# A change to a kernel

A Trainium2 kernel in Tile. Each change is traced through the code before it is run; then its result is given, and at the end why.

## The reference

~~~python
import math
import jax, jax.numpy as jnp
from jax import lax
import numpy as np
D_MODEL = 1024
BATCH = 1
SEQ = 512
DEPTH = 1
HEAD_DIM = 64
SWA_HEADS = 8
SWA_KV_HEADS = 2
SWA_GROUP = SWA_HEADS // SWA_KV_HEADS
WINDOW = 128
DIFF_HEADS = 4
DIFF_VDIM = 2 * HEAD_DIM
BLOCK = 128
D_FF = 2816
CONV_WIDTH = 3
RMS_EPS = 1e-6
NEG_INF = -1e30
SWA_Q = SWA_HEADS * HEAD_DIM
SWA_KV = SWA_KV_HEADS * HEAD_DIM
DIFF_QK = DIFF_HEADS * 2 * HEAD_DIM
DIFF_V = DIFF_HEADS * DIFF_VDIM
IN_COLS = SWA_Q + 2 * SWA_KV + 2 * DIFF_QK + DIFF_V + 2 * D_MODEL
kernel_name = "hybrid_swa_sink_diffattn_alibi_convffn_adaln"
def _rmsnorm(x, g):
    xf = x.astype(jnp.float32)
    y = xf * lax.rsqrt(jnp.mean(xf * xf, axis=-1, keepdims=True) + RMS_EPS)
    return (y * g.astype(jnp.float32)).astype(x.dtype)
def _alibi_slopes(n):
    return jnp.array([2.0 ** (-8.0 * (i + 1) / n) for i in range(n)], dtype=jnp.float32)
def _sliding_window_attention(q, k, v, sinks, slopes):
    b, s, _, d = q.shape
    nb = s // BLOCK
    qb = q.reshape(b, nb, BLOCK, SWA_KV_HEADS, SWA_GROUP, d)
    def with_prev(t):
        tb = t.reshape(b, nb, BLOCK, SWA_KV_HEADS, d)
        prev = jnp.concatenate([jnp.zeros_like(tb[:, :1]), tb[:, :-1]], axis=1)
        return jnp.concatenate([prev, tb], axis=2)
    kb, vb = with_prev(k), with_prev(v)
    scores = jnp.einsum('bnqkgd,bnskd->bnkgqs', qb, kb).astype(jnp.float32) * (d ** -0.5)
    qi = jnp.arange(BLOCK)[:, None]
    kj = jnp.arange(2 * BLOCK)[None, :]
    delta = qi + BLOCK - kj
    key_pos = jnp.arange(nb)[:, None, None] * BLOCK - BLOCK + kj[None]
    valid = (delta >= 0) & (delta < WINDOW) & (key_pos >= 0)
    bias = -slopes[:, :, None, None] * delta.astype(jnp.float32)
    scores = jnp.where(valid[None, :, None, None], scores + bias, NEG_INF)
    sink = jnp.broadcast_to(sinks.astype(jnp.float32).reshape(SWA_KV_HEADS, SWA_GROUP, 1, 1),
                            scores.shape[:-1] + (1,))
    probs = jax.nn.softmax(jnp.concatenate([scores, sink], axis=-1), axis=-1)[..., :-1]
    out = jnp.einsum('bnkgqs,bnskd->bnqkgd', probs.astype(v.dtype), vb)
    return out.reshape(b, s, SWA_HEADS * d)
def _diff_attention(q, k, v, lam, lam_init, subln_g, slopes):
    b, s = q.shape[:2]
    nb = s // BLOCK
    qb = jnp.moveaxis(q.reshape(b, nb, BLOCK, DIFF_HEADS, 2, HEAD_DIM), 1, 0)
    key_pos = jnp.arange(s)
    scale = HEAD_DIM ** -0.5
    def block_fn(args):
        qblk, n = args
        scores = jnp.einsum('bqhmd,bshmd->bhmqs', qblk, k).astype(jnp.float32) * scale
        q_pos = n * BLOCK + jnp.arange(BLOCK)
        delta = q_pos[:, None] - key_pos[None, :]
        scores = scores - slopes[:, None, None, None] * delta.astype(jnp.float32)
        scores = jnp.where(delta >= 0, scores, NEG_INF)
        p = jax.nn.softmax(scores, axis=-1)
        a = p[:, :, 0] - lam * p[:, :, 1]
        return jnp.einsum('bhqs,bshe->bqhe', a.astype(v.dtype), v)
    out = lax.map(block_fn, (qb, jnp.arange(nb)))
    out = jnp.moveaxis(out, 0, 1).reshape(b, s, DIFF_HEADS, DIFF_VDIM)
    out = _rmsnorm(out, subln_g) * (1.0 - lam_init)
    return out.reshape(b, s, DIFF_V)
def _conv_ffn(h, w_up, conv_w, conv_b, w_down):
    u = h @ w_up
    a, g = jnp.split(u, 2, axis=-1)
    s = a.shape[1]
    ap = jnp.pad(a, ((0, 0), (CONV_WIDTH - 1, 0), (0, 0)))
    a = ap[:, 0:s] * conv_w[0] + ap[:, 1:s + 1] * conv_w[1] + ap[:, 2:s + 2] * conv_w[2] + conv_b
    return (jax.nn.gelu(a, approximate=False) * g) @ w_down
def setup_inputs(seed: int = 0) -> dict:
    key = jax.random.key(seed)
    ks = jax.random.split(key, 20)
    nrm = lambda k, shape, s: jax.random.normal(k, shape, jnp.float32) * s
    D = D_MODEL
    return {
        "x": nrm(ks[0], (BATCH, SEQ, D), 1.0),
        "c": nrm(ks[1], (BATCH, D), 1.0),
        "w_ada": nrm(ks[2], (DEPTH, D, 6 * D), 0.5 * D ** -0.5),
        "b_ada": nrm(ks[3], (DEPTH, 6 * D), 0.02),
        "norm1_g": 1.0 + nrm(ks[4], (DEPTH, D), 0.02),
        "w_in": nrm(ks[5], (DEPTH, D, IN_COLS), D ** -0.5),
        "swa_sinks": nrm(ks[6], (DEPTH, SWA_HEADS), 1.0),
        "diff_lambda": nrm(ks[7], (DEPTH, 4, HEAD_DIM), 0.1),
        "diff_subln_g": 1.0 + nrm(ks[8], (DEPTH, DIFF_VDIM), 0.02),
        "w_branch_swa": nrm(ks[9], (DEPTH, SWA_Q, D), SWA_Q ** -0.5),
        "w_branch_diff": nrm(ks[10], (DEPTH, DIFF_V, D), DIFF_V ** -0.5),
        "w_out": nrm(ks[11], (DEPTH, D, D), D ** -0.5),
        "norm2_g": 1.0 + nrm(ks[12], (DEPTH, D), 0.02),
        "w_up": nrm(ks[13], (DEPTH, D, 2 * D_FF), D ** -0.5),
        "conv_w": nrm(ks[14], (DEPTH, CONV_WIDTH, D_FF), CONV_WIDTH ** -0.5),
        "conv_b": nrm(ks[15], (DEPTH, D_FF), 0.02),
        "w_down": nrm(ks[16], (DEPTH, D_FF, D), D_FF ** -0.5),
        "final_g": 1.0 + nrm(ks[17], (D,), 0.02),
    }
def reference(x, c, w_ada, b_ada, norm1_g, w_in, swa_sinks, diff_lambda, diff_subln_g,
              w_branch_swa, w_branch_diff, w_out, norm2_g, w_up, conv_w, conv_b, w_down, final_g):
    b, s, _ = x.shape
    sizes = [SWA_Q, SWA_KV, SWA_KV, DIFF_QK, DIFF_QK, DIFF_V, D_MODEL, D_MODEL]
    points = [int(p) for p in np.cumsum(sizes)[:-1]]
    slopes_swa = _alibi_slopes(SWA_HEADS).reshape(SWA_KV_HEADS, SWA_GROUP)
    slopes_diff = _alibi_slopes(DIFF_HEADS)
    cs = jax.nn.silu(c)
    for l in range(DEPTH):
        mod = cs @ w_ada[l] + b_ada[l]
        shift1, scale1, gate1, shift2, scale2, gate2 = [m[:, None, :] for m in jnp.split(mod, 6, axis=-1)]
        h = _rmsnorm(x, norm1_g[l]) * (1.0 + scale1) + shift1
        proj = h @ w_in[l]
        qa, ka, va, qd, kd, vd, ga, gd = jnp.split(proj, points, axis=-1)
        out_a = _sliding_window_attention(
            qa.reshape(b, s, SWA_HEADS, HEAD_DIM),
            ka.reshape(b, s, SWA_KV_HEADS, HEAD_DIM),
            va.reshape(b, s, SWA_KV_HEADS, HEAD_DIM),
            swa_sinks[l], slopes_swa)
        lam_init = 0.8 - 0.6 * math.exp(-0.3 * l)
        lp = diff_lambda[l].astype(jnp.float32)
        lam = jnp.exp(jnp.sum(lp[0] * lp[1])) - jnp.exp(jnp.sum(lp[2] * lp[3])) + lam_init
        out_d = _diff_attention(
            qd.reshape(b, s, DIFF_HEADS, 2, HEAD_DIM),
            kd.reshape(b, s, DIFF_HEADS, 2, HEAD_DIM),
            vd.reshape(b, s, DIFF_HEADS, DIFF_VDIM),
            lam, lam_init, diff_subln_g[l], slopes_diff)
        merged = (jax.nn.sigmoid(ga) * (out_a @ w_branch_swa[l])
                  + jax.nn.sigmoid(gd) * (out_d @ w_branch_diff[l]))
        x = x + gate1 * (merged @ w_out[l])
        h2 = _rmsnorm(x, norm2_g[l]) * (1.0 + scale2) + shift2
        x = x + gate2 * _conv_ffn(h2, w_up[l], conv_w[l], conv_b[l], w_down[l])
    return _rmsnorm(x, final_g)
_drawn_inputs = setup_inputs
def setup_inputs(seed=0):
    import zlib
    import numpy as np
    out = dict(_drawn_inputs(seed))
    spreads = {}
    factors = {'norm1_g': 8.0,
     'swa_sinks': 100.505,
     'diff_lambda': 3.973,
     'diff_subln_g': 27.309,
     'norm2_g': 8.0,
     'conv_b': 22.233,
     'final_g': 24.826}
    for name, (base, spread) in spreads.items():
        noise = np.random.default_rng([zlib.crc32(name.encode()), seed]).standard_normal(out[name].shape)
        drawn = base * np.exp(spread * noise) if base else spread * noise
        out[name] = __import__('jax').numpy.asarray(drawn.astype(out[name].dtype))
    for name, factor in factors.items():
        out[name] = (out[name] * factor).astype(out[name].dtype)
    return out
~~~

## The kernel

This version passes the check below. Parts that the changes do not touch are left out, as marked.

~~~python
from contextlib import ExitStack
import concourse.bass as bass
import concourse.tile as tile
from concourse import mybir
from concourse.masks import make_identity
from concourse._compat import with_exitstack
F32 = mybir.dt.float32
F32R = mybir.dt.float32r
AF = mybir.ActivationFunctionType
ALU = mybir.AluOpType
PSUM = bass.MemoryType.PSUM
P = 128
D = 1024
S = 512
KT = D // P
NT = S // P
DFF = 2816
FT = DFF // P
EPS = 1e-6
NEG = -1e30
LAM_INIT = 0.2
SWA_PAIRS = 4
DIFF_HEADS = 4
WB = 3
HP = 100000
ST = 6
ADA_EVERY = 8
ADA_EASY = 20
ADA_START = 4
STAT_LAG = 10
NORM_LAG = 16
SWA_FILL = (2, 2, 5, 2, 2, 2, 2, 3)
DIFF_FILL = (3, 2, 4, 2)
NCOL = 161
TILE_QA, TILE_QD, TILE_KD, TILE_GA, TILE_GD = -2, 2, 6, 10, 18
@with_exitstack
def kernel_body(
    ctx: ExitStack,
    tc: tile.TileContext,
# ... lines 40 to 45 stand in the diff
    swa_sinks: bass.AP,
    diff_lambda: bass.AP,
    w_branch_swa: bass.AP,
    w_branch_diff: bass.AP,
    w_out: bass.AP,
    w_up: bass.AP,
    w_down: bass.AP,
    final_g: bass.AP,
    out: bass.AP,
):
# ... lines 56 to 58 left out
    def pool(name, bufs=1, space=None, stack=ctx):
        kw = {} if space is None else {"space": space}
        return stack.enter_context(tc.tile_pool(name=name, bufs=bufs, reuse_waits="tile", **kw))
    cpool = pool("const")
# ... lines 63 to 65 left out
    def bank(tag, bufs, shape, name, dt=F32):
# ... lines 67 to 71 left out
    def tbank(name, shape=(P, S)):
        return bank("t", 2, list(shape), name)
# ... lines 74 to 82 left out
    def split(hi, lo, src):
        nc.scalar.copy(hi, src)
        nc.vector.tensor_sub(lo, src, hi.bitcast(F32))
# ... lines 86 to 92 left out
                nc.tensor.matmul(o, lhs[a], rhs[b], start=start, stop=stop)
    ident = cpool.tile([P, P], F32, name="ident")
    make_identity(nc, ident)
    ones = cpool.tile([P, P], F32, name="ones")
    nc.gpsimd.memset(ones, 1.0)
    warm = cpool.tile([P, 1], F32, name="warm")
    nc.vector.memset(warm, 0.0)
# ... lines 100 to 107 stand in the diff
    blate, n1g, n2g = cols[:, 24:56], cols[:, 56:64], cols[:, 64:72]
    cv, sublnc = cols[:, 72:160], cols[:, 160:161]
    sink = cpool.tile([P, 8], F32, name="sink")
    lamv = cpool.tile([P, 4, 64], F32, name="lamv")
    def rstd_start(ssq, n, d, wpool, plus=None):
        ms = wpool.tile([P, n], F32, tag="rs_a", bufs=3, name="ms")
        if plus is None:
            nc.vector.tensor_scalar(ms, ssq, 1.0 / d, EPS, ALU.mult, ALU.add)
        else:
            nc.vector.scalar_tensor_tensor(ms, ssq, 1.0 / d, plus, ALU.mult, ALU.add)
        r0 = wpool.tile([P, n], F32, tag="rs_c", bufs=3, name="r0")
        nc.gpsimd.tensor_tensor(r0, ms, mhalf[:, :n], ALU.pow)
        return ms, r0
    def rstd_end(dst, ms, r0, n, wpool):
        t = wpool.tile([P, n], F32, tag="rs_b", bufs=3, name="rt")
        if n == 1:
            nc.vector.scalar_tensor_tensor(t, r0, r0, ms, ALU.mult, ALU.mult)
        else:
            nc.vector.tensor_mul(t, r0, r0)
            nc.vector.tensor_mul(t, t, ms)
        nc.vector.scalar_tensor_tensor(dst, t, -3.0, r0, ALU.add, ALU.mult)
    def rstd_m2(dst, ssq, n, d, wpool, plus=None):
        rstd_end(dst, *rstd_start(ssq, n, d, wpool, plus), n, wpool)
# ... lines 131 to 134 left out
    hTh, hTl = parts_of("h"), parts_of("l")
    p1 = ExitStack()
    pp = pool("p1", stack=p1)
    xT = big.tile([P, KT // 2, 2 * S], F32, tag="qa", name="xT")
    adaw, w0, wts = {}, {}, {}
    def load_ada(k):
        if k % 4 < 2:
            adaw[k] = big.tile([P, 2, D], F32, tag=("outh", "outl")[k % 4], name=f"adaw{k}")
# ... lines 143 to 149 stand in the diff
    def x_of(k):
# ... lines 151 to 158 stand in the diff
        load_w0(k)
    nc.sync.dma_start(sink, swa_sinks[0].partition_broadcast(P))
    nc.sync.dma_start(
        lamv.rearrange("p a b -> p (a b)"), diff_lambda[0].rearrange("a b -> (a b)").partition_broadcast(P)
    )
    acc = [sbank("aka"), sbank("aqa0"), sbank("aqa1"), fbank("av0"), fbank("av1"), vbank("ava"), tbank("av2"), tbank("av3")]
    FEATURES = {0: 0, 5: 1, 1: 2, 2: 3}
    TOKENS = {3: 0, 4: 1, 6: 2, 7: 3}
    man = ExitStack()
    man.enter_context(tc.manual_schedule(engines={nc.vector.engine, nc.scalar.engine, nc.tensor.engine, nc.gpsimd.engine}))
# ... lines 169 to 175 stand in the diff
    nc.vector.reciprocal(cs, cs)
    nc.vector.tensor_mul(cs, cs, ccol)
    csb = big.tile([P, D], F32, tag="row", name="csb")
    for hf in range(2):
        for k in range(4):
# ... lines 181 to 243 stand in the diff
        w, h = ((0, 0), (1, 0), (0, 1))[p]
        start, stop = k == 0 and p == 0, k == KT - 1 and p == 2
        ht = (hTh, hTl)[h][k]
        if i in FEATURES:
            c = FEATURES[i] * P
            nc.tensor.matmul(acc[i], wts[k][w][:, c : c + P], ht, start=start, stop=stop)
        else:
            t = TOKENS[i] * P
# ... lines 252 to 258 stand in the diff
                product(k, i, 0)
        elif part == 1:
# ... lines 261 to 268 stand in the diff
    for k in range(KT):
        n = k + 1
        mm_k(k, 0)
        if n < KT:
            split_hi(n)
# ... lines 274 to 281 stand in the diff
            h_low(n)
        mm_k(k, 2)
    qsc = cpool.tile([P, 4], F32, name="qsc")
    for i in range(4):
        nc.gpsimd.memset(qsc[0:64, i : i + 1], 2.0 ** (i - 2))
        nc.gpsimd.memset(qsc[64:128, i : i + 1], 2.0 ** (i + 2))
    dsw = cpool.tile([P, 256], F32, name="dsw")
# ... lines 289 to 291 left out
    ddf = cpool.tile([P, 512], F32, name="ddf")
# ... lines 293 to 298 left out
    at = ExitStack()
# ... lines 300 to 303 left out
    def evac(hi, lo, src, scale=None):
        if scale is None:
            nc.scalar.copy(hi, src)
            nc.vector.tensor_sub(lo, src, hi.bitcast(F32))
        else:
            nc.scalar.activation(hi, src, AF.Copy, scale=scale)
            nc.vector.scalar_tensor_tensor(lo, src, scale, hi.bitcast(F32), ALU.mult, ALU.subtract)
    def evac_q(i):
        evac(qa[:, i, 0], qa[:, i, 1], acc6[i], qsc[:, i : i + 1])
    evac(ka[:, 0], ka[:, 1], acc[0])
    evac(qa[:, 0, 0], qa[:, 0, 1], acc[1], qsc[:, 0:1])
    vv = [big.tile([P, DIFF_HEADS, S], F32R, tag=f"vv{g}", name=f"vv{g}") for g in "hl"]
    vaT = big.tile([P, S], F32, tag="sq2", name="vaT")
    def keep_v(i):
        t = TOKENS[i] * P
        evac(*(v[:, :, t : t + P] for v in vv), acc[i].rearrange("p (h d) -> p h d", d=P))
    keep_v(3)
    evac(qa[:, 1, 0], qa[:, 1, 1], acc[2], qsc[:, 1:2])
    keep_v(4)
    nc.scalar.copy(vaT, acc[5])
    keep_v(6)
    keep_v(7)
    def turn_va():
        pv = tbank("pva")
        for t in range(NT):
            nc.tensor.transpose(pv[:, t * P : (t + 1) * P], vaT[:, t * P : (t + 1) * P], ident)
        pv3 = pv.rearrange("p (t d) -> p t d", t=NT)
        for a, cc in ((0, 0), (64, 192)):
            evac(va[:, 0, :, cc : cc + 64], va[:, 1, :, cc : cc + 64], pv3[:, :, a : a + 64])
    with tc.issue_after(tiles[KT - 1, 0].ins):
        nsink = cpool.tile([P, 8], F32, name="nsink")
        nc.vector.tensor_scalar_mul(nsink, sink, -1.0)
    def load_tile(n, name):
        r = raw_tile([P, KT, P], name)
        nc.sync.dma_start(r, w_tiles[n])
        return split_pair(r, [P, KT, P], name)
    man = ExitStack()
    man.enter_context(tc.manual_schedule(engines={nc.tensor.engine}))
    units, loaded, later = [], [], []
    current, tick = [], [0]
    def prefetch(most=2):
        while units and len(loaded) < most:
            load, run = units.pop(0)
            loaded.append((load(), run))
    def fill(n):
        for _ in range(n):
            if not current:
                prefetch(2 if tick[0] else 1)
                if loaded:
                    wts, run = loaded.pop(0)
                    current.append(run(wts))
                    if tick[0]:
                        prefetch()
            if tick[0] in (2, 7):
                prefetch(1 if tick[0] == 2 else 2)
            if current:
                try:
                    next(current[0])
                except StopIteration:
                    current.clear()
# ... lines 364 to 369 left out
            if tick[0] >= ADA_START and tick[0] % ADA_EVERY == 0:
                next(ada, None)
    def after(n, fn):
        later.append([n, fn])
    def steps(o, wts, rhs, nk, k0=0, cl=slice(0, P)):
# ... lines 375 to 379 left out
    hT = (hTh, hTl)
    class Pair:
        pass
    def swa_scores(i, n0):
        if n0 == 0:
            c = pairs[i] = Pair()
            c.mx, c.nm, c.lsum, c.es = (
                ap.tile([P, 2, NT], F32, tag=t, bufs=2, name=f"{t}{i}") for t in ("mx", "nm", "lsum", "es")
            )
            c.sb = [ap.tile([P, 2, P], F32, tag="st0", bufs=2, name=f"st{i}_0")]
            c.sb += [ap.tile([P, 2, 256], F32, tag="st", bufs=ST, name=f"st{i}_{n}") for n in range(1, NT)]
# ... lines 391 to 393 left out
        for n in (n0, n0 + 1):
            w = P if n == 0 else 2 * P
            k0 = max(0, n - 1) * P
            qs, ks = slice(n * P, (n + 1) * P), slice(k0, k0 + w)
# ... lines 398 to 413 left out
    def swa_softmax(i):
        with tc.high_priority(offset=HP):
            c = pairs[i]
            for j in range(2):
# ... lines 418 to 420 left out
                nc.scalar.activation(c.es[:, j], c.nm[:, j], AF.Exp, bias=sink[:, h : h + 1])
                for n in range(NT):
                    w = P if n == 0 else 2 * P
                    nc.scalar.activation(
                        c.sb[n][:, j, :w], c.sb[n][:, j, :w], AF.Exp, bias=c.nm[:, j, n : n + 1], scale=slope,
# ... lines 426 to 429 left out
                for n in range(NT):
                    w = P if n == 0 else 2 * P
                    nc.vector.tensor_scalar_mul(c.sb[n][:, j, :w], c.sb[n][:, j, :w], c.lsum[:, j, n : n + 1])
    def swa_transpose(i, j):
# ... lines 434 to 436 left out
        for b in range(2):
            wb = 512 if b == 0 else 384
            tp = tbank(f"tp{i}_{j}_{b}")
            for m in range(wb // P):
                kb, n = 2 * b + m // 2, 2 * b + m // 2 + m % 2
                off = (kb - max(0, n - 1)) * P
                nc.tensor.transpose(tp[:, m * P : (m + 1) * P], c.sb[n][:, j, off : off + P], ident)
# ... lines 444 to 446 left out
    def swa_values(i):
        o = vbank(f"oa{i}")
        for j in range(2):
            ph, pl = pairs[i].pT[j]
            vs = slice(P * j, P * j + P)
# ... lines 452 to 461 left out
    def add_q(i):
        def q(wts):
            o = fbank(f"pqa{i}")
            yield from steps(o, wts, hT, KT)
            evac(qa[:, i, 0], qa[:, i, 1], o, qsc[:, i : i + 1])
        units.append((lambda: load_tile(TILE_QA + i, f"wqa{i}"), q))
    def add_head(h):
        def q(wts):
            t = heads[h] = ap.tile([P, 4, S], F32R, tag="qk", bufs=2, name=f"qk{h}")
            o = fbank(f"pq{h}")
            yield from steps(o, wts, hT, KT)
            evac(t[:, 0], t[:, 1], o, 2.0 ** (2 * h - 1))
        def k(wts):
            t = heads[h]
            o = fbank(f"pk{h}")
            yield from steps(o, wts, hT, KT)
            evac(t[:, 2], t[:, 3], o)
        for run, n in ((q, TILE_QD), (k, TILE_KD)):
            units.append((lambda n=n: load_tile(n + h, f"w{n}_{h}"), run))
    AW = 384
    def diff_scores(*ss):
        ops = []
        for s in ss:
            h, n = divmod(s, NT)
# ... lines 486 to 499 left out
        for s, sps, w in ops:
            h, n = divmod(s, NT)
# ... lines 502 to 511 left out
    def diff_softmax(s):
        with tc.high_priority(offset=HP):
            h, n = divmod(s, NT)
# ... lines 515 to 518 left out
            for m in range(2):
                nc.scalar.activation(
                    pm[m], pm[m], AF.Exp, bias=mx[:, m : m + 1], scale=slope, accum_out=lsum[:, m : m + 1]
# ... lines 522 to 527 left out
    def diff_transpose(s):
        h, n = divmod(s, NT)
        if n == 0:
            aTs[h] = [ap.tile([P, 1664], F32R, tag=g, bufs=2, name=f"{g}{h}") for g in ("aTh", "aTl")]
        tp = tbank(f"td{h}_{n}")
        for k in range(n + 1):
            nc.tensor.transpose(tp[:, k * P : (k + 1) * P], probs[s][:, k * P : (k + 1) * P], ident)
# ... lines 535 to 537 left out
    def diff_values(h):
        aTh, aTl = aTs[h]
        o = vbank(f"od{h}")
        for k in range(NT):
            q0 = k * P
            mm3(
                o[:, q0:], vv[0][:, h, k * P : (k + 1) * P], vv[1][:, h, k * P : (k + 1) * P],
                aTh[:, k * AW + q0 : k * AW + 512], aTl[:, k * AW + q0 : k * AW + 512],
                k == 0, k == NT - 1,
            )
        sq = big.tile([P, S], F32, tag="sq2", name=f"sq{h}")
        of = big.tile([P, S], F32, tag=("kvA", "kvB")[h % 2], name=f"of{h}")
        nc.scalar.activation(sq, o, AF.Square)
        nc.scalar.activation(of, o, AF.Copy, scale=sublnc)
        def stats():
            pss = tbank(f"pss{h}", (P, NT))
            for n in range(NT):
                nc.tensor.matmul(pss[:, n : n + 1], sq[:, n * P : (n + 1) * P], ones[:, 0:1], start=True, stop=True)
            rs = ap.tile([P, NT], F32, tag="drs", bufs=2, name=f"drs{h}")
            rstd_m2(rs, pss, NT, P, ap)
            def spread():
                rb = tbank(f"rb{h}")
                for n in range(NT):
                    nc.tensor.transpose(rb[:, n * P : (n + 1) * P], rs[:, n : n + 1].to_broadcast([P, P]), ident)
                nc.vector.tensor_mul(of, of, rb)
                split(vv[0][:, h], vv[1][:, h], of)
            after(NORM_LAG, spread)
        after(STAT_LAG, stats)
    late_mod = cpool.tile([P, 32], F32, name="late_mod")
    def ada_rows():
        for idx in range(32):
            r = raw_tile([P, D], f"ra{idx}")
            nc.sync.dma_start(r, w_ada_t[2 * D + idx * P : 2 * D + (idx + 1) * P, :])
            with tc.high_priority(offset=HP // 2) if tick[0] > ADA_EASY else ExitStack():
                nc.vector.tensor_tensor_reduce(r, r, csb, 1.0, 0.0, ALU.mult, ALU.add, late_mod[:, idx : idx + 1])
            yield
    pair_w = {}
    def add_gate_a(j):
        def gate(wts):
            o = fbank(f"pga{j}")
            yield from steps(o, wts, hT, KT)
            nc.scalar.activation(ta[:, j], o, AF.Tanh, scale=0.5)
        def load():
            if j % 2 == 0:
                r = raw_tile([P, 4, 2 * P], f"wba{j}")
                for a in range(2):
                    nc.sync.dma_start(
                        r[64 * a : 64 * a + 64],
                        wba[256 * a : 256 * a + 256, j * P : (j + 2) * P].rearrange("(i p) n -> p i n", p=64),
                    )
                pair_w["a"] = split_pair(r, [P, 4, 2 * P], f"wba{j}")
            return pair_w["a"]
        def branch(wts):
            o = fbank(f"pA{j}")
            rhs = [[outa[b][:, k] for k in range(4)] for b in range(2)]
            yield from steps(o, wts, rhs, 4, cl=slice(j % 2 * P, j % 2 * P + P))
            nc.vector.scalar_tensor_tensor(ta[:, j], ta[:, j], 1.0, o, ALU.add, ALU.mult)
        units.append((lambda: load_tile(TILE_GA + j, f"wga{j}"), gate))
        units.append((load, branch))
    pairs, firsts, scored, probs, aTs = {}, {}, {}, {}, {}
    ada = ada_rows()
    add_q(2)
    add_q(3)
    add_head(0)
    add_head(1)
    with tc.issue_after(tiles[KT - 1].ins):
        fill(SWA_FILL[0])
    swa_scores(0, 0)
    with tc.issue_after(pairs[0].last.ins):
        fill(SWA_FILL[1])
        swa_scores(0, 2)
    with tc.issue_after(pairs[0].last.ins):
        swa_softmax(0)
        lp = cpool.tile([P, 2, 64], F32, name="lp")
        ls = cpool.tile([P, 2], F32, name="ls")
        nlam = cpool.tile([P, 1], F32, name="nlam")
# ... lines 614 to 620 left out
        fill(SWA_FILL[2] - 1)
    for i in range(SWA_PAIRS):
# ... lines 623 to 625 left out
        fill(SWA_FILL[3])
        swa_transpose(i, 0)
        fill(SWA_FILL[4])
# ... lines 629 to 631 left out
        fill(SWA_FILL[5])
        if more:
            swa_softmax(i + 1)
        fill(SWA_FILL[6])
        swa_values(i)
        fill(SWA_FILL[7])
    while units or loaded or current:
        fill(1)
    ta = big.tile([P, KT, S], F32, tag="qa", name="ta")
    for j in range(2):
        add_gate_a(j)
    diff_scores(0, 1)
    diff_softmax(0)
    diff_softmax(1)
    fill(DIFF_FILL[0])
    for s in range(4 * DIFF_HEADS):
        h, n = divmod(s, NT)
        if n == 0 and 0 < h < 3:
            add_head(h + 1)
        elif s == 12:
            add_gate_a(2)
            add_gate_a(3)
        fill(DIFF_FILL[1])
        nxt = {0: (), 1: (s + 1,), 2: (s + 1,), 3: (s + 1, s + 2)}[n] if s < 15 else ()
        if nxt:
            diff_scores(*nxt)
        fill(DIFF_FILL[2])
        diff_transpose(s)
        for z in nxt:
            diff_softmax(z)
        if n == 0 and h:
            diff_values(h - 1)
            fill(DIFF_FILL[3])
    for j in range(4, KT):
        add_gate_a(j)
    fill(1)
    diff_values(DIFF_HEADS - 1)
    while units or loaded or current:
        fill(1)
    at.close()
    bp = pool("mlp")
    def gpart(i, shape, name, dt=F32):
        if i < 2:
            return big.tile(shape, dt, tag=("vvh", "vvl")[i], name=name)
        return bp.tile(shape, dt, tag=f"gT{i}", name=name)
    mg = [[bp.tile([P, 2, S], F32R, tag="gx", bufs=5, name=f"mg{i}{b}") for b in "hl"] for i in range(2)]
    mg += [[bp.tile([P, 2, S], F32R, tag="gx", bufs=5, name="mg2h"), bp.tile([P, 2, S], F32R, tag="y", name="mg2l")]]
    mg += [[bp.tile([P, 2, S], F32R, tag="fgb", name="mg3h"), gpart(5, [P, 2, S], "mg3l", F32R)]]
    mgh, mgl = ([mg[k // 2][b][:, k % 2] for k in range(KT)] for b in range(2))
    tdall = gpart(2, [P, 3, S], "tdall")
    tds = {}
    def add_gate_d(j):
        def gate(wts):
            o = fbank(f"pgd{j}")
            yield from steps(o, wts, hT, KT)
            tds[j] = tdall[:, j % 3]
            nc.scalar.activation(tds[j], o, AF.Tanh, scale=0.5)
        units.append((lambda: load_tile(TILE_GD + j, f"wgd{j}"), gate))
    def add_merge(j):
        def load():
            if j % 2 == 0:
                r = raw_tile([P, 4, 2 * P], f"wbd{j}")
                nc.sync.dma_start(r, wbd[:, j * P : (j + 2) * P].rearrange("(i p) n -> p i n", p=P))
                wb = gpart(3, [P, 2, 4, 2 * P], f"wbd{j}", F32R)
# ... lines 696 to 699 left out
        def branch(wts):
            o = sbank(f"pB{j}")
            rhs = [[vv[b][:, k] for k in range(4)] for b in range(2)]
            yield from steps(o, wts, rhs, 4, cl=slice(j % 2 * P, j % 2 * P + P))
# ... lines 704 to 707 left out
        units.append((load, branch))
    for j in range(KT):
# ... lines 710 to 712 left out
    add_merge(KT - 1)
    while units or loaded or current or later:
        fill(1)
    for _ in ada:
        fill(1)
    while later:
        fill(1)
    man.close()
    def brow(dst, src):
        nc.gpsimd.dma_start(dst, src.partition_broadcast(P))
    TAIL = 3
    xnp = [gpart(i, [P, 2, D], f"xn{i}") for i in range(2)]
    g1b = gpart(4, [P, D], "g1b")
    nc.vector.tensor_add(late_mod, late_mod, blate)
    g1c, s2c, a2c, g2c = (late_mod[:, 8 * i : 8 * i + 8] for i in range(4))
    nc.vector.tensor_scalar_mul(g1c, g1c, 0.5)
    nc.vector.scalar_tensor_tensor(a2c, a2c, 1.0, n2g, ALU.add, ALU.mult)
    nc.vector.tensor_scalar_mul(a2c, a2c, -0.5)
    def spread_rows(dst, src, name):
        for hf in range(2):
            pr = tbank(f"{name}{hf}")
            for k in range(4):
                nc.tensor.transpose(pr[:, k * P : (k + 1) * P], src[:, 4 * hf + k : 4 * hf + k + 1].to_broadcast([P, P]), ident)
            nc.scalar.copy(dst[:, hf * S : (hf + 1) * S], pr)
    spread_rows(g1b, g1c, "pg1")
    g2row = big.tile([P, D], F32, tag="row", name="g2row")
    spread_rows(g2row, g2c, "pg2")
    g2b = [g2row[:, hf * S : (hf + 1) * S] for hf in range(2)]
    x1 = big.tile([P, NT, D], F32, tag="qa", name="x1")
    for t in range(NT):
        nc.sync.dma_start(x1[:, t], xd[t * P : (t + 1) * P, :])
    def eight(name):
        return [
            [tbank(name + "0"), tbank(name + "1")],
# ... lines 747 to 750 left out
    def load_rows(src, k, name, gate):
        r = raw_tile([P, D], name)
        nc.sync.dma_start(r, src[k * P : (k + 1) * P, :])
        nc.vector.tensor_mul(r, r, gate)
        return split_pair(r, [P, D], name)
    def tok_proj(acc, lh, ll, wts, nk, done, half_done=None):
        def step(k, t, hfs=(0, 1)):
# ... lines 758 to 760 left out
            for hf in hfs:
                sl = slice(hf * S, (hf + 1) * S)
                nc.tensor.matmul(acc[t][hf], a, wh[:, sl], start=k == 0, stop=False)
                nc.tensor.matmul(acc[t][hf], a, wl[:, sl], start=False, stop=False)
            for hf in hfs:
                sl = slice(hf * S, (hf + 1) * S)
                nc.tensor.matmul(acc[t][hf], b, wh[:, sl], start=False, stop=k == nk - 1)
        for k in range(nk - TAIL):
            for t in range(NT):
                step(k, t)
        for t in range(NT):
            for hfs in ((0,), (1,)) if t == NT - 1 else ((0, 1),):
                for k in range(nk - TAIL, nk):
                    step(k, t, hfs)
                if half_done is not None:
                    half_done(t, hfs)
# ... lines 777 to 781 left out
    wo = [load_rows(wout, k, f"wo{k}", g1b) for k in range(KT)]
    def add_and_stat(acc, dst, x, wpool, name):
        ss = []
        for hf in range(2):
            sl = slice(hf * S, (hf + 1) * S)
            nc.vector.tensor_add(dst[:, sl], x[:, sl], acc[hf])
            sq = wpool.tile([P, S], F32, tag="sq2", bufs=1, name=f"sq{name}{hf}")
            s1 = wpool.tile([P, 1], F32, tag="ss2", bufs=8, name=f"ss{name}{hf}")
            nc.scalar.activation(sq, dst[:, sl], AF.Square, accum_out=s1)
            if hf == 0:
                nc.vector.tensor_scalar(s1, s1, 1.0 / D, EPS, ALU.mult, ALU.add)
            ss.append(s1)
        rs = wpool.tile([P, 1], F32, tag="rs2", bufs=4, name=f"rs{name}")
        rstd_m2(rs, ss[1], 1, D, wpool, plus=ss[0])
# ... lines 796 to 804 left out
    W, R = {}, {}
    def load_raw(dst, blocks):
        nc.sync.dma_start(dst, upblock(*blocks[0]))
        for blk in blocks[1:]:
            nc.gpsimd.dma_start(dst, upblock(*blk), accum_op=ALU.add)
        return dst
# ... lines 811 to 820 left out
    SRC = dict(p1="a11", m5="s1", m6="s1", p2="a12", m7="s3", p3="s1", p4="a22")
    def sum_w(J, name):
        src = R[J, SRC[name]]
        nc.vector.tensor_add(src, src, R[J, "a11" if name == "m6" else "a12"])
    def cast_w(J, name):
# ... lines 826 to 828 left out
        nc.scalar.copy(W[J, name][0], R[J, SRC[name]])
# ... lines 830 to 832 left out
    def prep(J, name, dst=None):
        if dst is not None:
            split(dst[0], dst[1], R[J, SRC[name]])
            W[J, name] = dst
# ... lines 837 to 845 left out
    st = gpart(3, [P, 2, 4, 256], "s1_t1")
# ... lines 847 to 864 left out
    def psum(J, name):
        if name in ("m5", "p3"):
            b, h = bV, J % 2
        elif name == "p2":
# ... lines 869 to 873 left out
    def mul_slot(J, name, us=(0, 1)):
# ... lines 875 to 877 left out
        for u in us:
            cu = slice(u * P, (u + 1) * P)
            for k in range(4):
                for x, (w, b) in enumerate(((wh, bh_), (wh, bl_), (wl, bh_))):
                    nc.tensor.matmul(
                        o[u], w[:, k, cu], b[:, k], start=name in ("p1", "m5", "p2") and k == 0 and x == 0,
                        stop=k == 3 and x == 2, skip_group_check=True,
                    )
    def conv_bias(J, u):
        j = 2 * J + u
        nc.scalar.activation(grow(j), av[J][:, u], AF.Identity, bias=cv[:, 66 + j : 67 + j], scale=cv[:, 44 + j : 45 + j])
# ... lines 889 to 898 left out
    def behind(J, name):
# ... lines 900 to 904 left out
        lo, hi = slice(0, H), slice(H, S)
        for u in range(2):
            cc = grow(2 * J + u)
            if name == "p1":
                nc.scalar.copy(a[:, u, lo], o[u])
            elif name == "m5":
                nc.scalar.copy(g2[:, u], o[u])
            elif name == "m6":
                nc.scalar.copy(a[:, u, hi], o[u])
            elif name == "p2":
                nc.vector.tensor_add(a[:, u, lo], a[:, u, lo], o[u])
            elif name == "m7":
                nc.vector.scalar_tensor_tensor(g2[:, u], g2[:, u], -1.0, o[u], ALU.mult, ALU.subtract)
            elif name == "p3":
                nc.vector.tensor_add(a[:, u, hi], a[:, u, hi], o[u])
            elif name == "p4":
                nc.vector.scalar_tensor_tensor(cc[:, lo], o[u], -1.0, cc[:, lo], ALU.mult, ALU.mult)
            elif name == "c22":
# ... lines 923 to 925 left out
    def out_step(t, k, hfs=(0, 1)):
        wh, wl = wo[k]
        a, b = (m[k][:, t * P : (t + 1) * P] for m in (mgh, mgl))
        for hf in hfs:
            sl = slice(hf * S, (hf + 1) * S)
            nc.tensor.matmul(oacc[t][hf], a, wh[:, sl], start=k == 0, stop=False)
            nc.tensor.matmul(oacc[t][hf], a, wl[:, sl], start=False, stop=False)
        for hf in hfs:
            sl = slice(hf * S, (hf + 1) * S)
            nc.tensor.matmul(oacc[t][hf], b, wh[:, sl], start=False, stop=k == KT - 1)
    ssq, r2, xns = {}, {}, {}
    def add_x(t, hf):
        sl = slice(hf * S, (hf + 1) * S)
        nc.vector.tensor_add(x1[:, t, sl], x1[:, t, sl], oacc[t][hf])
    def square2(t, hfs=(0, 1)):
        for hf in hfs:
            sq = big.tile([P, S], F32, tag="sq2", name=f"sqo{t}{hf}")
            ssq[t, hf] = bp.tile([P, 1], F32, tag="ss2", bufs=8, name=f"sso{t}{hf}")
            nc.scalar.activation(sq, x1[:, t, hf * S : (hf + 1) * S], AF.Square, accum_out=ssq[t, hf])
    def norm_a(t):
        nc.vector.tensor_scalar(ssq[t, 0], ssq[t, 0], 1.0 / D, EPS, ALU.mult, ALU.add)
        r2[t] = rstd_start(ssq[t, 1], 1, D, bp, plus=ssq[t, 0])
# ... lines 948 to 954 left out
    def norm_halves(t, rs):
        nc.vector.tensor_scalar_mul(xns[t][:, :S], x1[:, t, :S], rs)
        nc.scalar.activation(xns[t][:, S:], x1[:, t, S:], AF.Copy, scale=rs)
# ... lines 958 to 965 left out
    def mod_one(dst, tp, g, kk, on_vector=False):
# ... lines 967 to 973 left out
    def early(g, part):
        src = (b11, b21)[g // 2][:, ks(g)]
# ... lines 976 to 984 left out
    def hi_t(i, src, q=slice(0, 4)):
        nc.scalar.copy(tt[i][:, 0, q], src[:, q])
    def lo_t(i, src, q=slice(0, 4)):
# ... lines 988 to 1251 left out
    def add_s4(g):
        sl = slice(*grp[g])
        nc.vector.tensor_sub(s4[:, sl], s2[:, sl], ablock(g, 1, 0))
    def add_s3(g):
        nc.vector.tensor_sub(ablock(g, 0, 1), s2[:, slice(*grp[g])], ablock(g, 1, 1))
    passes = [
        ("m1", dX, chained, lambda g: ablock(g, 0, 0), (0, 1), add_s2),
        ("m5", dZ, chained, lambda g: ablock(g, 0, 1), (1, 1), add_s4),
        ("m6", dY, chained, lambda g: s2[:, slice(*grp[g])], (1, 0), add_s3),
        ("p2", dX, streamed, lambda g: ablock(g, 1, 0), None, None),
        ("p3", dZ, seconds, lambda g: s4[:, slice(*grp[g])], (0, 1), None),
# ... lines 1263 to 1267 left out
    def square(t, hf):
        sq = big.tile([P, S], F32, tag="sq2", name=f"sqd{t}{hf}")
        s1 = bp.tile([P, 1], F32, tag="ss2", bufs=8, name=f"ssd{t}{hf}")
        nc.scalar.activation(sq, x1[:, t, hf * S : (hf + 1) * S], AF.Square, accum_out=s1)
        parts[t, hf] = s1
    def stat_start(t):
        a, b = parts[t, 0], parts[t, 1]
        nc.vector.tensor_scalar(a, a, 1.0 / D, EPS, ALU.mult, ALU.add)
        parts[t] = rstd_start(b, 1, D, bp, plus=a)
# ... lines 1277 to 1284 left out
    def after_pass(name):
        V = nc.vector
        two = range(2)
        if name == "m1":
            for u in two:
                nc.scalar.copy(m1[:, u], dX[u])
        elif name == "m6":
# ... lines 1292 to 1299 left out
        elif name == "m7":
# ... lines 1301 to 1314 left out
        elif name == "p3":
# ... lines 1316 to 1326 left out
        elif name == "p2":
# ... lines 1328 to 1336 left out
    def last_mul(u, sl=slice(0, S)):
        nc.vector.tensor_mul(m1[:, u, sl], dW[u][:, sl], gate(0)[:, sl])
    def last_add(u, sl=slice(0, S)):
        nc.vector.tensor_add(res(2 + u, 0)[:, sl], res(2 + u, 0)[:, sl], m1[:, u, sl])
        sq = big.tile([P, S], F32, tag="sq2", name=f"sqe{u}_{sl.start}")
        s1 = bp.tile([P, 1], F32, tag="ss2", bufs=8, name=f"sse{u}_{sl.start}")
        nc.scalar.activation(sq[:, sl], res(2 + u, 0)[:, sl], AF.Square, accum_out=s1)
        return s1
    def last_gain(u, sl=slice(0, S)):
        nc.vector.tensor_mul(m1[:, u, sl], res(2 + u, 0)[:, sl], fgb[:, sl])
    def partial(s1, plus=EPS):
        nc.vector.tensor_scalar(s1, s1, 1.0 / D, plus, ALU.mult, ALU.add)
# ... lines 1349 to 1352 left out
    def last_scale2(u, rs, q):
        nc.scalar.activation(res(2 + u, 1), e2[:, u], AF.Copy, scale=rs)
        q.dma_start(od[(2 + u) * P : (3 + u) * P, S:], res(2 + u, 1))
    def last_rows(todo):
# ... lines 1357 to 1360 left out
        c0, c1 = slice(0, H), slice(H, S)
# ... lines 1362 to 1364 left out
        for sl in (c0, c1):
            for g in todo:
                multiply(len(passes) - 1, g, 1, sl)
        for u in range(2):
            nc.scalar.activation(x1[:, u], x1[:, u], AF.Copy, scale=stat_end(u))
# ... lines 1370 to 1374 left out
        r0 = rstd_start(s0, 1, D, bp, plus=part[0])
# ... lines 1376 to 1378 left out
        rstd_end(rs0, *r0, 1, bp)
# ... lines 1380 to 1382 left out
        r1 = rstd_start(s2, 1, D, bp, plus=s1)
# ... lines 1384 to 1407 left out
    def multiply(i, g, u, sl=slice(0, S)):
# ... lines 1409 to 1411 left out
        cu = slice(u * P, (u + 1) * P)
        for q in range(n):
            first_mm = name in first and g == 0 and q == 0
            last_mm = g == len(grp) - 1 and q == n - 1
            for x, (a, b) in enumerate(((ah, wh), (ah, wl), (al, wh))):
                nc.tensor.matmul(
                    bank2[u][:, sl], a[:, q, cu], b[:, q, sl], start=first_mm and x == 0, stop=last_mm and x == 2,
                    skip_group_check=name not in first,
# ... lines 1420 to 1424 left out
    for i in range(len(passes)):
# ... lines 1426 to 1432 left out
                multiply(i, g, u)
        if tail:
            last_rows(range(NG - tail, NG))
        else:
            tasks = after_pass(passes[i][0])
            if i < 2:
# ... lines 1439 to 1445 stand in the diff
def kernel(**inputs):
    import numpy as _np
    import concourse.bacc as _bacc
    from concourse.bass_utils import run_bass_kernel_spmd as _run
    nc = _bacc.Bacc("TRN2", target_bir_lowering=False, num_devices=1)
    arrays, args = {}, []
    by_column = [
        _np.asarray(inputs[name]).reshape(-1, P).T
        for name in ("c", "b_ada", "norm1_g", "norm2_g", "conv_w", "conv_b", "diff_subln_g")
    ]
    laid = dict(inputs)
# ... lines 1457 to 1462 stand in the diff
        [w[:, 512:768], qa[:, 0], qa[:, 1], w[:, 1792:2304]], axis=1
    ).reshape(KT, P, D)
    rest = _np.concatenate([qa[:, 2], qa[:, 3], w[:, 768:1792], w[:, 2304:]], axis=1)
    laid["w_tiles"] = rest.reshape(KT, P, -1, P).transpose(2, 1, 0, 3)
    for name in _INS:
        a = _np.ascontiguousarray(laid[name])
        arrays[f"in_{name}_dram"] = a
        args.append(nc.dram_tensor(f"in_{name}_dram", a.shape, mybir.dt.from_np(a.dtype), kind="ExternalInput").ap())
    for i, (shape, dtype) in enumerate(_OUTS):
        dt = mybir.dt.from_np(_np.dtype(dtype))
# ... lines 1473 to 1477 left out
~~~

## The check

Each version is built for the chip and then run in the instruction-level simulator with its race detector on. The run must end, and the outputs must be finite and agree with the reference within bounds. A version can fail by a data race, a semaphore race, a deadlock, NaN or inf, wrong values, a read of memory that it has not written, or a refusal by the build. The simulator fills memory that was never written with NaN and refuses most reads of bytes that still belong to an earlier tile. Tile gives a tile its slot at its first write; tiles of one tag take their slots in the order in which the code first writes them, while other ready work may be reordered; a deadlock over slots is found when the kernel is built.

## Change 1, to the kernel above

~~~diff
--- before.py
+++ after.py
@@ -40,6 +40,7 @@
     x: bass.AP,
     x_t: bass.AP,
     columns: bass.AP,
+    w_ada_0: bass.AP,
     w_ada_t: bass.AP,
     w_first: bass.AP,
     w_tiles: bass.AP,
@@ -100,8 +101,6 @@
     nc.scalar.activation(warm, warm, AF.Exp)
     mhalf = cpool.tile([P, 4], F32, name="mhalf")
     nc.gpsimd.memset(mhalf, -0.5)
-    zeros = cpool.tile([P, NT], F32, name="zeros")
-    nc.gpsimd.memset(zeros, 0.0)
     cols = cpool.tile([P, NCOL], F32, name="cols")
     nc.scalar.dma_start(cols, columns)
     ccol, bsh, bsc1 = cols[:, 0:8], cols[:, 8:16], cols[:, 16:24]
@@ -143,7 +142,8 @@
         else:
             adaw[k] = pp.tile([P, 2, D], F32, tag="adaw", bufs=2, name=f"adaw{k}")
         for j in range(2):
-            nc.sync.dma_start(adaw[k][:, j], w_ada_t[(1 - j) * D + k * P : (1 - j) * D + (k + 1) * P, :])
+            src = w_ada_t[(1 - j) * D + k * P : (1 - j) * D + (k + 1) * P, :] if k or j else w_ada_0
+            nc.sync.dma_start(adaw[k][:, j], src)
     def load_w0(k):
         w0[k] = raw_tile([P, D], f"w0_{k}")
         nc.sync.dma_start(w0[k], w_first[k])
@@ -151,8 +151,7 @@
         return xT[:, k // 2, k % 2 * S : k % 2 * S + S]
     for p in range(KT // 2):
         nc.sync.dma_start(xT[:, p], x_t[p])
-        if p == 2:
-            load_ada(0)
+    load_ada(0)
     load_w0(0)
     for k in range(1, KT):
         load_ada(k)
@@ -169,7 +168,7 @@
     def keep_warm(n):
         for i in range(n):
             nc.tensor.matmul(acc[5][:, :P], ones, ones, start=True, stop=True)
-    keep_warm(4)
+    keep_warm(10)
     cs = cpool.tile([P, 8], F32, name="cs")
     nc.scalar.activation(cs, ccol, AF.Exp, scale=-1.0)
     nc.vector.tensor_scalar_add(cs, cs, 1.0)
@@ -181,63 +180,67 @@
             nc.tensor.transpose(
                 acc[hf][:, k * P : (k + 1) * P], cs[:, 4 * hf + k : 4 * hf + k + 1].to_broadcast([P, P]), ident
             )
-        nc.scalar.copy(csb[:, hf * S : (hf + 1) * S], acc[hf])
     nc.vector.tensor_scalar_add(bsc1, bsc1, 1.0)
     nc.vector.tensor_scalar_mul(n1g, n1g, -0.5)
     nc.vector.tensor_scalar_mul(sublnc, sublnc, -0.5 * (1.0 - LAM_INIT))
     cb = cpool.tile([P, 8], F32, name="cb")
     nc.vector.tensor_mul(cb, bsc1, n1g)
-    mods = {}
+    nc.vector.tensor_copy(csb[:, :S], acc[0])
+    mods = {k: pp.tile([P, 16], F32, tag="mod", bufs=3, name=f"mod{k}") for k in range(KT)}
     def mod_rows(k, j):
-        if k not in mods:
-            mods[k] = pp.tile([P, 16], F32, tag="mod", bufs=3, name=f"mod{k}")
         a = adaw[k][:, j]
         nc.vector.tensor_tensor_reduce(a, a, csb, 1.0, 0.0, ALU.mult, ALU.add, mods[k][:, 2 + j : 3 + j])
-    def mod_end(k):
+    def mod_end(k, sums):
         m = mods[k]
-        nc.scalar.activation(m[:, 0:1], m[:, 2:3], AF.Identity, bias=cb[:, k : k + 1], scale=n1g[:, k : k + 1])
-        nc.scalar.activation(m[:, 1:2], m[:, 3:4], AF.Identity, bias=bsh[:, k : k + 1])
+        nc.scalar.activation(m[:, 0:1], sums[0], AF.Identity, bias=cb[:, k : k + 1], scale=n1g[:, k : k + 1])
+        nc.scalar.activation(m[:, 1:2], sums[1], AF.Identity, bias=bsh[:, k : k + 1])
     def split_hi(k):
         pl, nb = (wp, WB) if k % 2 == 0 else (pp, 2)
         wts[k] = [pl.tile([P, D], F32R, tag=g, bufs=nb, name=f"{g}0{k}") for g in ("whi", "wlo")]
         nc.scalar.copy(wts[k][0], w0[k])
     def split_lo(k):
         nc.vector.tensor_sub(wts[k][1], w0[k], wts[k][0].bitcast(F32))
-    stat = acc[6][:, 0:NT]
-    nc.tensor.matmul(stat, ones, zeros, start=True, stop=True)
-    def sums(sq):
-        for c in range(2):
-            for t in range(NT):
-                nc.tensor.matmul(
-                    stat[:, t : t + 1], sq[:, c, t * P : (t + 1) * P], ones[:, 0:1], start=False, stop=True,
-                    skip_group_check=True,
-                )
+    NB = 48
+    def head_mod():
+        for a in range(KT):
+            nc.tensor.matmul(
+                acc[3][:, :NB], adaw[0][:, 0, a * P : (a + 1) * P], cs[:, a : a + 1].to_broadcast([P, NB]),
+                start=a == 0, stop=a == KT - 1,
+            )
+    stat = acc[6][:, : NT * NB].rearrange("p (t n) -> p t n", n=NB)
+    keep_warm(3)
+    def sums(p):
+        for t in range(NT):
+            nc.tensor.matmul(
+                stat[:, t], sqs[p][:, t * P : (t + 1) * P], ones[:, :NB], start=p == 0, stop=p == KT // 2 - 1,
+                skip_group_check=True,
+            )
+    sqs = [pp.tile([P, 2 * S], F32, tag="sq", bufs=4, name=f"sq{p}") for p in range(KT // 2)]
     for p in range(KT // 2):
-        sq = pp.tile([P, 2, S], F32, tag="sq", bufs=2, name=f"sq{p}")
-        if p < 3:
-            nc.scalar.activation(sq.rearrange("p c s -> p (c s)"), xT[:, p], AF.Square)
-        else:
-            mod_rows(0, 0)
-            nc.scalar.activation(sq[:, 0], xT[:, p, :S], AF.Square)
-            nc.vector.tensor_mul(sq[:, 1], xT[:, p, S:], xT[:, p, S:])
-        sums(sq)
-        keep_warm(4)
-    ms, r0 = rstd_start(stat, NT, D, pp)
+        nc.scalar.activation(sqs[p], xT[:, p], AF.Square)
+        if p == 1:
+            nc.scalar.copy(csb[:, S:], acc[1])
+        nc.vector.tensor_add(sqs[p][:, :S], sqs[p][:, :S], sqs[p][:, S:])
+        sums(p)
+    ms, r0 = rstd_start(stat[:, :, 0], NT, D, pp)
+    head_mod()
     mod_rows(0, 1)
     rst = pp.tile([P, NT], F32, name="rst")
     rstd_end(rst, ms, r0, NT, pp)
-    mod_end(0)
     split_hi(0)
+    mod_end(0, [acc[3][:, 0:1], mods[0][:, 3:4]])
     for t in range(NT):
         nc.tensor.transpose(acc[7][:, t * P : (t + 1) * P], rst[:, t : t + 1].to_broadcast([P, P]), ident)
     rstb = pp.tile([P, S], F32, name="rstb")
     hfs, tiles = {}, {}
-    def scale_x(k):
-        nc.vector.tensor_mul(x_of(k), x_of(k), acc[7] if k == 0 else rstb)
-    def h_tile(k):
-        hfs[k] = pp.tile([P, S], F32, tag="hf", bufs=2, name=f"hf{k}")
-        for dst in (hTh[k], hfs[k]):
-            tiles[k] = nc.scalar.activation(dst, x_of(k), AF.Identity, bias=mods[k][:, 1:2], scale=mods[k][:, 0:1])
+    ALL = slice(0, S)
+    def scale_x(k, sl=ALL):
+        nc.vector.tensor_mul(x_of(k)[:, sl], x_of(k)[:, sl], (rstb if k else acc[7])[:, sl])
+    def h_tile(k, which, sl=ALL):
+        if k not in hfs:
+            hfs[k] = pp.tile([P, S], F32, tag="hf", bufs=2, name=f"hf{k}")
+        dst = (hTh[k], hfs[k])[which]
+        tiles[k] = nc.scalar.activation(dst[:, sl], x_of(k)[:, sl], AF.Identity, bias=mods[k][:, 1:2], scale=mods[k][:, 0:1])
     def h_low(k):
         tiles[k, 0] = nc.vector.tensor_sub(hTl[k], hfs[k], hTh[k].bitcast(F32))
     def product(k, i, p):
@@ -252,7 +255,7 @@
             nc.tensor.matmul(acc[i], ht[:, t : t + P], wts[k][w][:, S:], start=start, stop=stop)
     def mm_k(k, part):
         if k < KT - 1:
-            for i in range(8):
+            for i in (3, 4, 6, 7, 0, 1, 2, 5) if k == 0 else range(8):
                 product(k, i, part)
         elif part == 0:
             for i in range(8):
@@ -261,8 +264,11 @@
             for i in range(8):
                 product(k, i, 1)
                 product(k, i, 2)
-    scale_x(0)
-    h_tile(0)
+    keep_warm(6)
+    for sl in (slice(0, S // 2), slice(S // 2, S)):
+        scale_x(0, sl)
+        h_tile(0, 0, sl)
+    h_tile(0, 1)
     nc.scalar.copy(rstb, acc[7])
     split_lo(0)
     h_low(0)
@@ -274,8 +280,9 @@
             scale_x(n)
             mod_rows(n, 0)
             mod_rows(n, 1)
-            mod_end(n)
-            h_tile(n)
+            mod_end(n, [mods[n][:, 2 + j : 3 + j] for j in range(2)])
+            for x in range(2):
+                h_tile(n, x)
         mm_k(k, 1)
         if n < KT:
             split_lo(n)
@@ -1439,7 +1446,7 @@
                 for _ in tasks:
                     pass
 _INS = [
-    "x", "x_t", "columns", "w_ada_t", "w_first", "w_tiles", "swa_sinks", "diff_lambda",
+    "x", "x_t", "columns", "w_ada_0", "w_ada_t", "w_first", "w_tiles", "swa_sinks", "diff_lambda",
     "w_branch_swa", "w_branch_diff", "w_out", "w_up", "w_down", "final_g",
 ]
 _OUTS = [((1, 512, 1024), "float32")]
@@ -1457,6 +1464,8 @@
     laid["columns"] = _np.concatenate(by_column, axis=1)
     laid["w_ada_t"] = _np.asarray(inputs["w_ada"])[0].T
     laid["x_t"] = _np.asarray(inputs["x"])[0].T.reshape(KT // 2, 2, P, S).transpose(0, 2, 1, 3)
+    ada = _np.asarray(inputs["w_ada"])[0].reshape(KT, P, -1, P)
+    laid["w_ada_0"] = ada[:, :, KT].transpose(1, 0, 2).reshape(P, D)
     w = _np.asarray(inputs["w_in"])[0]
     qa = w[:, :512].reshape(D, 2, 4, 64).transpose(0, 2, 1, 3).reshape(D, 4, P)
     laid["w_first"] = _np.concatenate(
~~~

### Trace

1. Diff, in order.
- Hunk 1: new DRAM argument `w_ada_0`.
- Hunk 2: `zeros` tile and its memset removed.
- Hunk 3: `load_ada(0)` takes `w_ada_0` for k=0, j=0.
- Hunk 4: `load_ada(0)` moves after the four x loads.
- Hunk 5: `keep_warm(10)` into acc[5].
- Hunk 6: csb halves copied by Vector (acc[0]) and, later, Scalar (acc[1]). Eight `mods` tiles named up front on tag "mod", 3 slots. `mod_end(k, sums)`. `head_mod` writes acc[3][:, :48]. `stat` becomes acc[6][:, :192] as [P, 4, 48]. `sqs` is four [P, 1024] tiles, bufs=4. `h_tile` and `scale_x` gain halves.
- Hunks 7 to 9: order 3,4,6,7,0,1,2,5 at k=0; halved first tile; new `mod_end` call.
- Hunks 10 and 11: `_INS` gains the name, and the host lays out `w_ada_0`.

2. Does `w_ada_0` hold the right numbers? `ada` is reshaped to (8, 128, 48, 128) = [a, p, b, m]. `ada[:, :, KT]` takes b=8, columns 1024..1151, the first 128 of scale1. After the transpose, entry [p, a*128+m] = w_ada[a*128+p, 1024+m]. `ccol` comes from `c.reshape(-1, P).T`, so cs[p, a] belongs to feature a*128+p. `head_mod` contracts p and sums a=0..7, giving out[m] = scale1[m] in each of 48 columns. The old j=0 source was row (1-0)*D + 0, also scale1. The value agrees. The shape [128, 1024] matches `adaw[0][:, 0]`, and the signature order matches `_INS`.

3. Is the accumulation in acc[3] sound? One region, columns 0..47, `start=a == 0`, and `stop=a == KT - 1`. No other group is opened in that bank among these eight matmuls. Only a=0 clears bits, so a=1..7 add. Both operands are F32 in SBUF, and the output is 192 bytes of one bank. Scalar then reads `acc[3][:, 0:1]` in `mod_end`. `product(0, 3, 0)` overwrites acc[3] later, and Tile tracks that write after read.

4. `mods`: eight `tile()` calls on three slots. Slots are taken at first write: mods[0] at `mod_rows(0, 1)`, mods[1] inside the k=0 trip, and so on in order. mods[3] needs mods[0] finished, whose last reader `h_tile(0, 1)` precedes it in program order. Column 2 of mods[0] is never written, yet `mod_end(0, [acc[3][:, 0:1], mods[0][:, 3:4]])` does not read it. No unwritten read there.

5. csb: the first half is written by `nc.vector.tensor_copy(csb[:, :S], acc[0])`, the second by `nc.scalar.copy(csb[:, S:], acc[1])` at p=1. The first whole read is `mod_rows(0, 1)`, traced after the loop. Both writers come before it.

6. `sqs`: Scalar squares all 1024 columns of xT[:, p], Vector folds the second half into the first, and four matmuls read the first 512 columns. Each tile has its own slot. The growth is 2 x 4096 = 8192 bytes per partition in pool p1. The neighbouring pools are only partly printed, so the total cannot be formed.

7. Now the bank of `stat`. All four regions t=0..3 are columns 0..47, 48..95, 96..143 and 144..191 of acc[6], 768 bytes inside one 2 KiB bank, all on 128 partitions. The flags are `start=p == 0, stop=p == KT // 2 - 1`. Are four groups open together in one bank?
- p=0, t=0: start clears the written bits of the bank, writes 0..47 and sets their bits.
- p=0, t=1: start clears the whole bank's bits again, including 0..47, and writes 48..95.
- p=0, t=2: the same, leaving bits only on 96..143.
- p=0, t=3: the same, leaving bits only on 144..191.

Data of t=0..2 is still present, but its bits are clear. The Trainium skill's PSUM page states that a `first_mm` matmul clears bits over the whole 2 KiB bank in the quadrants it writes, and that a later matmul without it overwrites where the bit is clear.

8. Next trips.
- p=1, t=0: start False, bits of 0..47 clear, so the p=0 sum is replaced and the bits are set. Likewise t=1 and t=2.
- p=1, t=3: bits set, so it adds.
- p=2 (middle): all bits are set, so all four add.
- p=3 (last): all add.

Final: t=3 holds p=0+1+2+3. t=0,1,2 hold p=1+2+3 only. The features 0..255 of x are missing from the sum of squares for tokens 0..383.

9. Does any line close this? The removed code wrote `nc.tensor.matmul(stat, ones, zeros, start=True, stop=True)` once over all four columns and then used `start=False` everywhere, so every bit was set before any sum. That line is gone. `keep_warm(3)` writes acc[5], another bank. `skip_group_check=True` is on these matmuls, so a group check does not stand in the way and the program runs on.

10. Size of the error. `rstd_start(stat[:, :, 0], NT, D, pp)` divides by 1024 while about 768 squares were summed, so the mean is about 0.75 and rst is about 1.155 times too large for three quarters of the tokens. x is finite and 768 random squares remain, so no zero or NaN arises. h is g*(1+scale)*x*rst plus shift, with norm1_g near 8, so q and k grow by 15% and their scores by up to about 33% before the softmax. v, and both sigmoid gates, change as well. No later normalisation removes a scale on h that enters scores and sigmoids, and x1 then adds the altered branch to the unaltered x.

11. Remaining places. acc[7] is written by the rst transposes and read by `scale_x(0, sl)` and by `nc.scalar.copy(rstb, acc[7])`, both traced before `product(0, 7, 0)`, so the changed order 3,4,6,7 only waits. acc[6] is read by `rstd_start` before its first product. `h_tile(0, 0, sl)` reads the half that `scale_x(0, sl)` just scaled, and `h_tile(0, 1)` reads both; hfs[0] is complete before `h_low(0)`. `tiles[KT - 1]` is still set by the last `h_tile`. In manual order no engine's stream asks for a value produced later behind its own wait.

12. Weighing. The lost p=0 partial sums occur on every schedule, since TensorE takes these matmuls in program order. The only competing doubt is the 8 KiB of space, which cannot be totalled. The forecast is finite but wrong values, from the four interleaved groups in acc[6].

Verdict before the run: it gives wrong values (chance of passing: 8 in 100).

### Result

The version gave wrong values.

~~~text
output 0 (1, 512, 1024): relative error 4.769e-01 (under 2e-2 is asked for); farthest at (0, 303, 326): 94.09748840332031 for -104.02577209472656
~~~

## Trying a fix

Steps 7 and 8 found it: four groups in acc[6] each start at p=0. Token 303 of the message is in t=2, one of the three that lose p=0, consistent with relative error 4.769e-01. One repair is to leave one clearing start in the bank.

~~~diff
--- before.py
+++ after.py
@@ -213,5 +213,5 @@
         for t in range(NT):
             nc.tensor.matmul(
-                stat[:, t], sqs[p][:, t * P : (t + 1) * P], ones[:, :NB], start=p == 0, stop=p == KT // 2 - 1,
+                stat[:, t], sqs[p][:, t * P : (t + 1) * P], ones[:, :NB], start=p == 0 and t == 0, stop=p == KT // 2 - 1,
                 skip_group_check=True,
             )
~~~

Only p=0, t=0 now clears the bank, on all 128 partitions. At p=0 the other three groups find clear bits on their disjoint columns and overwrite; every later matmul adds. TensorE keeps this order, so each token gets all four sums. No tile, space or semaphore is added. The remaining risk is a second wrong value hidden by the large first error, but the printed layout of w_ada_0 and the halved tiles agree. Chance of passing: 92 in 100.

The patched version passed the check.

The run confirms that the patched version agrees with the reference within bounds, so no second error beyond those bounds lay behind the first; no chip ran it. The patch cures the fault: it changes one flag, adds no wait, tile or matmul and gives up no part of the change. It still relies on TensorE taking the p=0, t=0 matmul first in acc[6], which the loop order supplies.

## Why change 1 failed

The Trainium skill's PSUM page gives the rule: a first matmul clears the written bits of its whole 2 KiB bank in the quadrants it writes, so two groups open there at once cannot both use one. One way that works for groups on disjoint columns is a single such start, on the first matmul issued there. Before the change, one zero matmul over all of `stat` set every bit, and the sums used `start=False`. A chip is harmed too: the page records the lost partial sum as measured, with no error raised.

The trace in hindsight. The forecast was right. Steps 7 and 8 decided it, and step 9 found what had protected the earlier kernel. Recounted: 4 × 48 × 4 = 768 bytes, 8192 bytes of growth in `sqs`, and 1.155 squared is about 1.33. The space doubt of step 6 is settled for this check: the build went through, and the patched version keeps the four `sqs` slots. The claim in step 11 about engine streams rested partly on left-out lines.

To carry over. When several accumulation groups interleave in the same quadrants of one PSUM bank, follow the written bits of each group through the first two rounds. Where `skip_group_check=True` is set, do not count on a group check to object.
